# A change to a kernel

A Trainium2 kernel in Tile. Each change is traced through the code before it is run; then its result is given, and at the end why.

## The inputs

From the reference program:

~~~python
D_MODEL = 1024
BATCH = 1
SEQ = 512
DEPTH = 2
DEC_BATCH = 8
DEC_SEQ = 1
PAST_LEN = 1024
PAGE_SIZE = 128
N_A_LAYERS = DEPTH // 2
N_B_LAYERS = DEPTH - N_A_LAYERS
HG_HEADS = 8
HG_DK = D_MODEL // HG_HEADS
HG_DV = D_MODEL // HG_HEADS
HG_CHUNK = 64
N_Q_HEADS = 16
N_KV_HEADS = 4
GROUP = N_Q_HEADS // N_KV_HEADS
HEAD_DIM = D_MODEL // N_Q_HEADS
WINDOW = 128
D_FF = 4 * D_MODEL
ROPE_THETA = 10000.0
EPS = 1e-6
ATTN_SCALE = 1.0 / math.sqrt(HEAD_DIM)
kernel_name = "yoco_hgrn2_swa_sink_decoder_step"
F32 = jnp.float32
_drawn_inputs = setup_inputs
def setup_inputs(seed: int = 0) -> dict:
    key = jax.random.key(seed)
    ks = jax.random.split(key, 32)
    n = lambda k, shape, s: jax.random.normal(k, shape, dtype=F32) * s
    D = D_MODEL
    return {
        "x_prompt": n(ks[0], (BATCH, SEQ, D), 1.0),
        "x_sample": n(ks[1], (DEC_BATCH, DEC_SEQ, D), 1.0),
        "c_prompt": n(ks[2], (BATCH, D), 1.0),
        "c_sample": n(ks[3], (DEC_BATCH, D), 1.0),
        "state_hgrn": n(ks[4], (N_A_LAYERS, DEC_BATCH, HG_HEADS, HG_DK, HG_DV), 0.3),
        "cache_k": n(ks[5], (DEC_BATCH, WINDOW, N_KV_HEADS, HEAD_DIM), 1.0),
        "cache_v": n(ks[6], (DEC_BATCH, WINDOW, N_KV_HEADS, HEAD_DIM), 1.0),
        "w_ada": n(ks[7], (DEPTH, D, 6 * D), 0.5 * D ** -0.5),
        "b_ada": n(ks[8], (DEPTH, 6 * D), 0.02),
        "norm1_g": 1.0 + n(ks[9], (DEPTH, D), 0.02),
        "norm2_g": 1.0 + n(ks[10], (DEPTH, D), 0.02),
        "hg_w_in": n(ks[11], (N_A_LAYERS, D, 4 * D), D ** -0.5),
        "hg_w_out": n(ks[12], (N_A_LAYERS, D, D), D ** -0.5),
        "hg_lower_bounds": n(ks[13], (N_A_LAYERS, D), 0.1),
        "hg_gn_g": 1.0 + n(ks[14], (N_A_LAYERS, HG_DV), 0.02),
        "kv_w_ada": n(ks[15], (D, 2 * D), 0.5 * D ** -0.5),
        "kv_b_ada": n(ks[16], (2 * D,), 0.02),
        "kv_norm_g": 1.0 + n(ks[17], (D,), 0.02),
        "w_kv": n(ks[18], (D, 2 * N_KV_HEADS * HEAD_DIM), D ** -0.5),
        "k_norm_g": 1.0 + n(ks[19], (HEAD_DIM,), 0.02),
        "w_q": n(ks[20], (N_B_LAYERS, D, N_Q_HEADS * HEAD_DIM), D ** -0.5),
        "q_norm_g": 1.0 + n(ks[21], (N_B_LAYERS, HEAD_DIM), 0.02),
        "sinks": n(ks[22], (N_B_LAYERS, N_Q_HEADS), 0.5),
        "w_o": n(ks[23], (N_B_LAYERS, N_Q_HEADS * HEAD_DIM, D), (N_Q_HEADS * HEAD_DIM) ** -0.5),
        "w_up": n(ks[24], (DEPTH, D, D_FF), D ** -0.5),
        "w_down": n(ks[25], (DEPTH, D_FF, D), D_FF ** -0.5),
    }
def setup_inputs(seed=0):
    import zlib
    import numpy as np
    out = dict(_drawn_inputs(seed))
    spreads = {}
    factors = {'norm1_g': 2.794,
     'norm2_g': 4.55,
     'hg_gn_g': 8.0,
     'kv_norm_g': 8.929,
     'k_norm_g': 7.855,
     'q_norm_g': 64.0,
     'sinks': 64.0,
     'kv_b_ada': 2.837}
    for name, (base, spread) in spreads.items():
        noise = np.random.default_rng([zlib.crc32(name.encode()), seed]).standard_normal(out[name].shape)
        drawn = base * np.exp(spread * noise) if base else spread * noise
        out[name] = __import__('jax').numpy.asarray(drawn.astype(out[name].dtype))
    for name, factor in factors.items():
        out[name] = (out[name] * factor).astype(out[name].dtype)
    return out
~~~

## The kernel

This version passes the check below.

~~~python
from contextlib import ExitStack
import concourse.bass as bass
import concourse.tile as tile
from concourse import mybir
from concourse.masks import make_identity
from concourse._compat import with_exitstack
F32 = mybir.dt.float32
F32R = mybir.dt.float32r
U32 = mybir.dt.uint32
AF = mybir.ActivationFunctionType
ALU = mybir.AluOpType
AX = mybir.AxisListType
P = 128
D = 1024
KT = D // P
L = 512
NS = 8
T = L + NS
HEADS = 8
NB = L // P
FF = 4096
NQ, NKV, HD = 16, 4, 64
GROUP = NQ // NKV
EPS = 1e-6
SCALE = 0.125
LEVELS = (1, 2, 4, 8, 16)
WB = 4
PRIO = 400
HALVES = ((0, 256), (256, 520))
SH1, SC1, G1, SH2, SC2, G2 = range(6)
KVSH, KVSC = 12, 13
def _ap(base, offset, dims):
    return bass.AP(base.tensor, base.offset + offset, [list(base.ap[0])] + [list(d) for d in dims])
@with_exitstack
def yoco_kernel(ctx: ExitStack, tc: tile.TileContext, I, O, dbg=None):
    nc = tc.nc
    pe, dve, act, pool, sp = nc.tensor, nc.vector, nc.scalar, nc.gpsimd, nc.sync
    def open_pool(stack, name, bufs=1, psum=False):
        if psum:
            return stack.enter_context(tc.tile_pool(name=name, bufs=bufs, space=bass.MemoryType.PSUM))
        return stack.enter_context(tc.tile_pool(name=name, bufs=bufs))
    cst = open_pool(ctx, "cst")
    wp = open_pool(ctx, "wp", 2)
    actp = open_pool(ctx, "actp")
    tmp = open_pool(ctx, "tmp", 4)
    adas = {}
    mmp = open_pool(ctx, "mmp", 4, psum=True)
    psp = open_pool(ctx, "psp", 4, psum=True)
    def ps():
        return psp.tile([P, 512], F32, name="ps")
    def mmt():
        return mmp.tile([P, 512], F32, name="mm")
    def dump(name, ap):
        if dbg is not None and name in dbg:
            sp.dma_start(out=dbg[name], in_=ap)
    ident = cst.tile([P, P], F32, name="ident")
    make_identity(nc, ident)
    ones = cst.tile([P, P], F32, name="ones")
    pool.memset(ones, 1.0)
    X = cst.tile([P, KT, T], F32, name="X")
    MOD = cst.tile([P, 14, KT, 9], F32, name="MOD")
    cT = cst.tile([P, KT, 32], F32, name="cT")
    BT = cst.tile([P, 112], F32, name="BT")
    GT = cst.tile([P, 49], F32, name="GT")
    lbt = cst.tile([P, 2, KT], F32, name="lbt")
    acc = cst.tile([P, 5 * P], F32, name="acc")
    pool.memset(acc[:, T:], 0.0)
    pool.memset(cT, 0.0)
    expo = cst.tile([P, 8], F32, name="expo")
    pool.memset(expo, -0.5)
    N1 = [GT[:, 8 * l:8 * l + 8] for l in range(2)]
    N2 = [GT[:, 16 + 8 * l:24 + 8 * l] for l in range(2)]
    KVN = GT[:, 32:40]
    GN = GT[:, 48:49]
    def bc(ap, axis, n):
        a = ap.unsqueeze(axis)
        s = list(a.shape)
        s[axis] = n
        return a.broadcast_to(s)
    def ada(vec, half):
        if vec < 12:
            src = I["w_ada"][vec // 6, :, (vec % 6) * D + half * 512:(vec % 6) * D + half * 512 + 512]
        else:
            src = I["kv_w_ada"][:, (vec - 12) * D + half * 512:(vec - 12) * D + half * 512 + 512]
        src = src.rearrange("(r k p) f -> r p k f", p=P, k=4)
        acc_ps = ps()
        for r in range(2):
            wt = adas["p"].tile([P, 4, 512], F32, name="adaw")
            sp.dma_start(out=wt, in_=src[r])
            for kk in range(4):
                pe.matmul(acc_ps[32 * kk:32 * kk + 32, :], cT[:, 4 * r + kk, :], wt[:, kk, :],
                          start=(r == 0), stop=(r == 1))
        sb = tmp.tile([P, 512], F32, name="adasb", bufs=1)
        act.copy(sb, acc_ps)
        tp = ps()
        for t in range(4):
            pe.transpose(out=tp[:, t * P:(t + 1) * P], in_=sb[:, t * P:(t + 1) * P], identity=ident)
        red = tmp.tile([P, 4, 9], F32, name="adared", bufs=1)
        dve.tensor_reduce(red, tp.rearrange("p (t g j) -> p t j g", t=4, g=4)[:, :, 0:9, :], axis=AX.X, op=ALU.add)
        ks = slice(half * 4, half * 4 + 4)
        b = BT[:, vec * 8 + half * 4:vec * 8 + half * 4 + 4]
        dst = MOD[:, vec, ks, :]
        dve.tensor_tensor(dst, red, bc(b, 2, 9), ALU.add)
        g = {SC1: N1[0], SC2: N2[0], 6 + SC1: N1[1], 6 + SC2: N2[1], KVSC: KVN}.get(vec)
        if g is not None:
            dve.scalar_tensor_tensor(dst, dst, 1.0, bc(g[:, ks], 2, 9), ALU.add, ALU.mult)
    def square_acc(j, h):
        a, b = HALVES[h]
        if j == 0:
            act.activation(acc[:, a:b], X[:, 0, a:b], AF.Square)
        else:
            sq = tmp.tile([P, 264], F32, name="sq", tag="t")
            act.activation(sq[:, 0:b - a], X[:, j, a:b], AF.Square)
            dve.tensor_tensor(acc[:, a:b], acc[:, a:b], sq[:, 0:b - a], ALU.add)
    def rstd_bcast(h):
        a, b = HALVES[h]
        t0, nt = ((0, 2), (2, 3))[h]
        pm = ps()
        for t in range(nt):
            pe.matmul(pm[:, t:t + 1], acc[:, (t0 + t) * P:(t0 + t + 1) * P], ones[:, 0:1], start=True, stop=True)
        rs = tmp.tile([P, 2, 3], F32, name="rs", bufs=2)
        dve.tensor_scalar(rs[:, 0, 0:nt], pm[:, 0:nt], 1.0 / D, EPS, ALU.mult, ALU.add)
        pool.tensor_tensor(rs[:, 1, 0:nt], rs[:, 0, 0:nt], expo[:, 0:nt], ALU.pow)
        dg = tmp.tile([P, 3, P], F32, name="dg", bufs=1)
        dve.tensor_tensor(dg[:, 0:nt], bc(ident, 1, nt), bc(rs[:, 1, 0:nt], 2, P), ALU.mult)
        rb = ps()
        pe.matmul(rb[:, 0:b - a], ones, dg.rearrange("p a b -> p (a b)")[:, 0:b - a], start=True, stop=True)
        return rb[:, 0:b - a]
    def split_into(dst_hi, dst_lo, src, lo_eng=None):
        act.copy(dst_hi, src)
        (lo_eng or dve).tensor_tensor(dst_lo, src, dst_hi.bitcast(F32), ALU.subtract)
    def modulate(A, rb, h, va, vb):
        a = HALVES[h][0]
        for j in range(KT):
            t = tmp.tile([P, 264], F32, name="h0", tag="t")[:, 0:256]
            dve.scalar_tensor_tensor(t, X[:, j, a:a + 256], MOD[:, va, j, 8:9], rb[:, 0:256], ALU.mult, ALU.mult)
            hi = A[:, 0, j, a:a + 256]
            act.activation(hi, t, AF.Identity, bias=MOD[:, vb, j, 8:9])
            dve.scalar_tensor_tensor(A[:, 1, j, a:a + 256], t, MOD[:, vb, j, 8:9], hi.bitcast(F32),
                                     ALU.add, ALU.subtract)
            if h and j == 0:
                hs = tmp.tile([P, KT, NS], F32, name="hs", bufs=1)
                dve.tensor_tensor(hs, X[:, :, L:T], MOD[:, va, :, 0:NS], ALU.mult)
                dve.tensor_tensor(hs, hs, bc(rb[:, 256:264], 1, KT), ALU.mult)
                dve.tensor_tensor(hs, hs, MOD[:, vb, :, 0:NS], ALU.add)
                split_into(A[:, 0, :, L:T], A[:, 1, :, L:T], hs)
    def new_A():
        return actp.tile([P, 2, KT, T], F32R, name="A")
    def load_w(src):
        nk, cols = src.shape[0] // P, src.shape[1]
        raw = wp.tile([P, 2048], F32, name="wraw")[:, 0:nk * cols].rearrange("p (k f) -> p k f", k=nk)
        sp.dma_start(out=raw, in_=src.rearrange("(k p) f -> p k f", p=P))
        return raw
    def split_w(raw, lo_eng=None):
        nk, cols = raw.shape[1], raw.shape[2]
        w = wp.tile([P, 2, 1024], F32R, name="wsp", bufs=WB)[:, :, 0:nk * cols]
        w = w.rearrange("p s (k f) -> p s k f", k=nk)
        split_into(w[:, 0], w[:, 1], raw, lo_eng)
        return w
    def mm_half(w, A, h, k0=0):
        a, b = HALVES[h]
        nk = w.shape[2]
        m = mmt()
        for k in range(nk):
            for wi, ai in ((0, 0), (0, 1), (1, 0)):
                pe.matmul(m[:, 0:b - a], w[:, wi, k, :], A[:, ai, k0 + k, a:b],
                          start=(k == 0 and wi == 0 and ai == 0), stop=(k == nk - 1 and wi == 1))
        return m[:, 0:b - a]
    def residual(m, j, h, vg):
        a = HALVES[h][0]
        xv = X[:, j, a:a + 256]
        dve.scalar_tensor_tensor(xv, m[:, 0:256], MOD[:, vg, j, 8:9], xv, ALU.mult, ALU.add)
        if h:
            t = tmp.tile([P, NS], F32, name="xst")
            dve.tensor_tensor(t, m[:, 256:264], MOD[:, vg, j, 0:NS], ALU.mult)
            dve.tensor_tensor(X[:, j, L:T], X[:, j, L:T], t, ALU.add)
    def project(wsrc, A, vg, k0=0, nk=KT, by_half=False, lo_eng=None, after=None):
        for hs in (((0,), (1,)) if by_half else ((0, 1),)):
            for s in range(4):
                raw = load_w(wsrc[k0 * P:(k0 + nk) * P, s * 256:(s + 1) * 256])
                for f in range(2):
                    w = split_w(raw[:, :, f * P:(f + 1) * P], lo_eng)
                    for h in hs:
                        residual(mm_half(w, A, h, k0), 2 * s + f, h, vg)
                        if after:
                            after(2 * s + f, h)
    def mlp(l, A, up, fill, after):
        U = {}
        def up_chunk(c):
            u = up.tile([P, 2, KT, T], F32R, name="u")
            for s in range(4):
                raw = load_w(I["w_up"][l, :, c * D + s * 256:c * D + (s + 1) * 256])
                for f in range(2):
                    w = split_w(raw[:, :, f * P:(f + 1) * P])
                    j = 2 * s + f
                    for h in range(2):
                        a, b = HALVES[h]
                        m = mm_half(w, A, h)
                        r = tmp.tile([P, 264], F32, name="rl", tag="t")[:, 0:b - a]
                        act.activation(r, m, AF.Relu)
                        dve.tensor_tensor(r, r, r, ALU.mult)
                        split_into(u[:, 0, j, a:b], u[:, 1, j, a:b], r)
                if fill:
                    ada(*fill.pop(0))
            U[c] = u
        def down_chunk(c):
            project(I["w_down"][l, c * D:(c + 1) * D, :], U.pop(c), 6 * l + G2, by_half=(c == 3 and l == 0),
                    after=after if c == 3 else None)
        up_chunk(0)
        for c in range(1, 4):
            up_chunk(c)
            down_chunk(c - 1)
        down_chunk(3)
    stA = ctx.enter_context(ExitStack())
    adas["p"] = open_pool(stA, "adaA", 1)
    with ExitStack() as st:
        sup = open_pool(st, "sup")
        keep = adas["p"]
        adas["p"] = open_pool(st, "adaS", 5)
        C = sup.tile([72, P], F32, name="C")
        sp.dma_start(out=C[0:64, :], in_=I["c_sample"].rearrange("j (k p) -> (j k) p", p=P))
        sp.dma_start(out=C[64:72, :], in_=I["c_prompt"].rearrange("j (k p) -> (j k) p", p=P))
        sig = sup.tile([72, P], F32, name="sig")
        act.activation(sig, C, AF.Sigmoid)
        dve.tensor_tensor(sig, sig, C, ALU.mult)
        p0 = ps()
        pe.transpose(out=p0[:, 0:72], in_=sig, identity=ident[0:72, 0:72])
        dve.tensor_copy(cT[:, :, 0:9], p0[:, 0:72].rearrange("p (j k) -> p k j", k=KT))
        BR = sup.tile([112, P], F32, name="BR")
        sp.dma_start(out=BR[0:96, :], in_=I["b_ada"].rearrange("l (r p) -> (l r) p", p=P))
        sp.dma_start(out=BR[96:112, :], in_=I["kv_b_ada"].rearrange("(r p) -> r p", p=P))
        GR = sup.tile([49, P], F32, name="GR")
        for r0, n in ((0, "norm1_g"), (16, "norm2_g"), (40, "hg_lower_bounds"), (48, "hg_gn_g")):
            src = I[n].rearrange("l (r p) -> (l r) p", p=P)
            sp.dma_start(out=GR[r0:r0 + src.shape[0], :], in_=src)
        sp.dma_start(out=GR[32:40, :], in_=I["kv_norm_g"].rearrange("(r p) -> r p", p=P))
        p1 = ps()
        pe.transpose(out=p1[:, 0:112], in_=BR, identity=ident[0:112, 0:112])
        pe.transpose(out=p1[:, 112:161], in_=GR, identity=ident[0:49, 0:49])
        dve.tensor_copy(BT, p1[:, 0:112])
        dve.tensor_copy(GT, p1[:, 112:161])
        for v in (SH1, SC1):
            ada(v, 0)
        xs = sup.tile([NS, D], F32, name="xs")
        sp.dma_start(out=xs, in_=I["x_sample"].rearrange("b t d -> (b t) d"))
        xt = sup.tile([P, NB, D], F32, name="xt")
        for n in range(NB):
            sp.dma_start(out=xt[:, n, :], in_=I["x_prompt"][0, n * P:(n + 1) * P, :])
        p2 = ps()
        for j in range(KT):
            pe.transpose(out=p2[:, j * NS:(j + 1) * NS], in_=xs[:, j * P:(j + 1) * P], identity=ident[0:NS, 0:NS])
        dve.tensor_copy(X[:, :, L:T], p2[:, 0:64].rearrange("p (j s) -> p j s", s=NS))
        for j in range(KT):
            pj = ps()
            for n in range(NB):
                pe.transpose(out=pj[:, n * P:(n + 1) * P], in_=xt[:, n, j * P:(j + 1) * P], identity=ident)
            dve.tensor_copy(X[:, j, 0:L], pj)
            for h in range(2):
                square_acc(j, h)
        for v in (SH1, SC1):
            ada(v, 1)
        lraw = GT[:, 40:48]
        lm = sup.tile([P, 4, KT], F32, name="lm")
        dve.tensor_copy(lm[:, 0], lraw)
        dve.tensor_tensor(lm[:, 1], lraw, lm[:, 0], ALU.subtract)
        act.activation(lm[:, 1], lm[:, 1], AF.Exp)
        dve.reciprocal(lm[:, 2], lm[:, 1])
        dve.tensor_tensor(lm[:, 3], lm[:, 1], lm[:, 2], ALU.mult)
        dve.tensor_tensor(lbt[:, 0], lm[:, 3], lm[:, 3], ALU.subtract)
        dve.tensor_scalar(lbt[:, 1], lbt[:, 0], -1.0, 1.0, ALU.mult, ALU.add)
        adas["p"] = keep
    A = new_A()
    for h in range(2):
        modulate(A, rstd_bcast(h), h, SC1, SH1)
    dump("X0", X)
    with ExitStack() as st:
        hg = open_pool(st, "hg")
        hg2 = open_pool(st, "hg2", 2)
        o32 = hg.tile([P, HEADS, T], F32, name="o32")
        masks = hg.tile([P, len(LEVELS), P], F32, name="masks")
        sp.dma_start(out=masks, in_=I["hg_masks"].rearrange("l s t -> s l t"))
        masks_u = masks.bitcast(U32)
        dlt = hg.tile([P, 10], F32, name="dlt")
        sp.dma_start(out=dlt, in_=I["hg_delta"])
        smps = [hg.tile([P, 3, 4, 32], F32, name=f"smp{i}") for i in range(2)]
        for t in smps:
            pool.memset(t, 0.0)
        fss = [hg.tile([P, 2, NS], F32, name=f"fs{i}") for i in range(2)]
        win = I["hg_w_in"][0]
        def proj(grp, head, act_A):
            w = split_w(load_w(win[:, grp * D + head * P:grp * D + (head + 1) * P]), pool)
            for h in range(2):
                yield HALVES[h], mm_half(w, act_A, h)
        def proj_head(hd):
            KQ = hg2.tile([P, 2, T], F32, name="KQ")
            E = hg2.tile([P, 2, T], F32, name="E")
            V = hg2.tile([P, T], F32, name="V")
            pool.memset(E[:, 0, 0:L], 1.0)
            for (a, b), m in proj(1, hd, A):
                with tc.high_priority(offset=PRIO):
                    s = hg2.tile([P, 264], F32, name="sg")[:, 0:b - a]
                    act.activation(s, m, AF.Sigmoid)
                    dve.tensor_scalar(E[:, 1, a:b], s, lbt[:, 1, hd:hd + 1], lbt[:, 0, hd:hd + 1], ALU.mult, ALU.add)
                    dve.tensor_scalar(KQ[:, 0, a:b], E[:, 1, a:b], -1.0, 1.0, ALU.mult, ALU.add)
            for (a, b), m in proj(0, hd, A):
                with tc.high_priority(offset=PRIO):
                    s = hg2.tile([P, 264], F32, name="sg")[:, 0:b - a]
                    act.activation(s, m, AF.Sigmoid)
                    dve.tensor_tensor(KQ[:, 1, a:b], m, s, ALU.mult)
            for (a, b), m in proj(2, hd, A):
                with tc.high_priority(offset=PRIO):
                    act.copy(V[:, a:b], m)
            i, smp, fs = hd % 2, smps[hd // 2 % 2], fss[hd // 2 % 2]
            pool.tensor_copy(smp[:, 0:2, i, 0:NS], KQ[:, :, L:T])
            pool.tensor_copy(smp[:, 2, i, 0:NS], V[:, L:T])
            pool.tensor_copy(fs[:, i, :], E[:, 1, L:T])
            return KQ, E, V
        def gram(lhs, rhs):
            g = ps()
            for c in range(NB):
                pe.matmul(g[:, c * P:(c + 1) * P], lhs[:, c * P:(c + 1) * P], rhs[:, c * P:(c + 1) * P],
                          start=True, stop=True)
            return g.rearrange("p (c t) -> p c t", c=NB)
        def scan_head(h, KQ, E, V):
            att = hg2.tile([P, NB, P], F32, name="att")
            vT = ps()
            for c in range(NB):
                pe.transpose(out=vT[:, c * P:(c + 1) * P], in_=V[:, c * P:(c + 1) * P], identity=ident)
            vts = hg2.tile([P, L], F32, name="vts", bufs=1)
            act.copy(vts, vT)
            g = gram(KQ[:, 0, :], KQ[:, 1, :])
            dve.tensor_tensor(att, g, bc(ident, 1, NB), ALU.mult)
            big = {}
            for li, m in enumerate((1, 2, 4, 8, 16, 32, 64)):
                nb = L // (2 * m)
                dims = [[2 * m, nb], [T + m, 2], [1, m]]
                QK = hg2.tile([P, L], F32, name="QK", bufs=3)
                dve.tensor_tensor(_ap(QK, 0, [[2 * m, nb], [m, 2], [1, m]]), _ap(KQ, 0, dims), _ap(E, 0, dims), ALU.mult)
                tot = _ap(E, T + 2 * m - 1, [[2 * m, nb], [-m, 2], [0, m]])
                dve.tensor_tensor(_ap(E, 0, dims), _ap(E, 0, dims), tot, ALU.mult)
                if m <= 16:
                    g = gram(QK, QK)
                    dve.copy_predicated(att, bc(masks_u[:, li, :], 1, NB), g)
                else:
                    big[m] = QK
            g = ps()
            for c in range(NB):
                q = big[64][:, c * P:(c + 1) * P]
                pe.matmul(g[0:64, c * 64:(c + 1) * 64], q[:, 0:64], q[:, 64:128], start=True, stop=True)
            for c in range(NB):
                for b in range(2):
                    q = big[32][:, c * P + 64 * b:c * P + 64 * b + 64]
                    pe.matmul(g[64 * b:64 * b + 32, 256 + c * 32:256 + (c + 1) * 32], q[:, 0:32], q[:, 32:64],
                              start=True, stop=True)
            act.copy(att[0:64, :, 64:128], g[0:64, 0:256].rearrange("p (c t) -> p c t", c=NB))
            for b in range(2):
                act.copy(att[64 * b:64 * b + 32, :, 64 * b + 32:64 * b + 64],
                         g[64 * b:64 * b + 32, 256:384].rearrange("p (c t) -> p c t", c=NB))
            dve.tensor_tensor(KQ[:, :, 0:L], KQ[:, :, 0:L], E[:, :, 0:L], ALU.mult)
            kT = ps()
            for c in range(NB):
                pe.transpose(out=kT[:, c * P:(c + 1) * P], in_=KQ[:, 0, c * P:(c + 1) * P], identity=ident)
            kts = hg2.tile([P, L], F32, name="kts", bufs=1)
            act.copy(kts, kT)
            kv = ps()
            for c in range(NB):
                pe.matmul(kv[:, c * P:(c + 1) * P], kts[:, c * P:(c + 1) * P], vts[:, c * P:(c + 1) * P],
                          start=True, stop=True)
            S = hg2.tile([P, NB, P], F32, name="S", bufs=1)
            act.copy(S[:, 0], kv[:, 0:P])
            for c in range(1, NB):
                dve.scalar_tensor_tensor(S[:, c], S[:, c - 1], E[:, 1, c * P + P - 1:c * P + P], kv[:, c * P:(c + 1) * P],
                                         ALU.mult, ALU.add)
            sp.dma_start(out=O["hg_p"][0, 0, h], in_=S[:, NB - 1])
            po = ps()
            for c in range(NB):
                cs = slice(c * P, (c + 1) * P)
                pe.matmul(po[:, cs], att[:, c, :], vts[:, cs], start=True, stop=(c == 0))
                if c:
                    pe.matmul(po[:, cs], KQ[:, 1, cs], S[:, c - 1], start=False, stop=True)
            sq = hg2.tile([P, NB, P], F32, name="osq", bufs=1)
            act.activation(sq, po.rearrange("p (c v) -> p c v", c=NB), AF.Square)
            ms = hg2.tile([P, NB], F32, name="oms")
            dve.tensor_reduce(ms, sq, axis=AX.X, op=ALU.add)
            dve.tensor_scalar(ms, ms, 1.0 / P, EPS, ALU.mult, ALU.add)
            pool.tensor_tensor(ms, ms, expo[:, 0:NB], ALU.pow)
            dve.tensor_tensor(sq, po.rearrange("p (c v) -> p c v", c=NB), bc(ms, 2, P), ALU.mult)
            pt = ps()
            for c in range(NB):
                pe.transpose(out=pt[:, c * P:(c + 1) * P], in_=sq[:, c, :], identity=ident)
            act.activation(o32[:, h, 0:L], pt, AF.Copy, scale=GN)
        def sample_pair(p):
            smp, fs = smps[p % 2], fss[p % 2]
            S = hg.tile([P, 2, NS, P], F32, name="Ss")
            for i in range(2):
                sp.dma_start(out=S[:, i], in_=I["state_hgrn"][0, :, 2 * p + i].rearrange("b d v -> d b v"))
            tp = ps()
            pe.transpose(out=tp[:, 0:P], in_=smp[:, 0].rearrange("p a b -> p (a b)"), identity=ident)
            pe.transpose(out=tp[:, P:2 * P], in_=smp[:, 2].rearrange("p a b -> p (a b)"), identity=ident)
            kT = hg2.tile([P, 2, P], F32, name="skT", bufs=1)
            dve.tensor_tensor(kT, bc(tp[:, 0:P], 1, 2), bc(dlt[:, 8:10], 2, P), ALU.mult)
            vx = hg2.tile([P, NS, P], F32, name="vx", bufs=1)
            dve.tensor_tensor(vx, bc(tp[:, P:2 * P], 1, NS), bc(dlt[:, 0:8], 2, P), ALU.mult)
            for i in range(2):
                pool.tensor_tensor(S[:, i], S[:, i], bc(fs[:, i], 2, P), ALU.mult)
                for b in range(2):
                    kv = ps()
                    pe.matmul(kv, kT[:, i, :], vx[:, 4 * b:4 * b + 4, :], start=True, stop=True)
                    sv = S[:, i, 4 * b:4 * b + 4, :]
                    dve.tensor_tensor(sv, sv, kv.rearrange("p (b v) -> p b v", b=4), ALU.add)
                sp.dma_start(out=O["hg_s"][0, :, 2 * p + i].rearrange("b d v -> d b v"), in_=S[:, i])
            oo = hg2.tile([P, NS, P], F32, name="vx", bufs=1)[0:64]
            for b in range(2):
                po = ps()
                for i in range(2):
                    pe.matmul(po[32 * i:32 * i + 32, :], smp[:, 1, i, :], S[:, i, 4 * b:4 * b + 4, :], start=True, stop=True)
                dve.tensor_tensor(oo[:, 4 * b:4 * b + 4, :], po[0:64, :].rearrange("p (b v) -> p b v", b=4),
                                  bc(dlt[0:64, 4 * b:4 * b + 4], 2, P), ALU.mult)
            od = hg2.tile([64, P], F32, name="od", bufs=1)
            dve.tensor_reduce(od, oo.rearrange("p b v -> p v b"), axis=AX.X, op=ALU.add)
            sq = hg2.tile([64, P], F32, name="odq", bufs=1)
            ms = hg2.tile([64, 1], F32, name="odm")
            act.activation(sq, od, AF.Square, accum_out=ms)
            dve.tensor_scalar(ms, ms, 1.0 / P, EPS, ALU.mult, ALU.add)
            pool.tensor_tensor(ms, ms, expo[0:64, 0:1], ALU.pow)
            dve.tensor_scalar(od, od, ms, None, ALU.mult)
            pt = ps()
            pe.transpose(out=pt[:, 0:64], in_=od, identity=ident[0:64, 0:64])
            act.activation(o32[:, 2 * p:2 * p + 2, L:T], pt[:, 0:64].rearrange("p (i r) -> p i r", i=2)[:, :, 0:NS],
                           AF.Copy, scale=GN)
        fillA = [(v, h) for v in (G1, SH2, SC2) for h in range(2)]
        for hd in range(HEADS):
            c = proj_head(hd)
            scan_head(hd, *c)
            if hd % 2:
                sample_pair(hd // 2)
            if hd > 1:
                ada(*fillA.pop(0))
        dump("o32", o32)
        for hd in range(HEADS):
            for (a, b), m in proj(3, hd, A):
                s = hg2.tile([P, 264], F32, name="sg")[:, 0:b - a]
                act.activation(s, m, AF.Sigmoid)
                dve.tensor_tensor(s, m, s, ALU.mult)
                pool.tensor_tensor(o32[:, hd, a:b], o32[:, hd, a:b], s, ALU.mult)
        A = new_A()
        for j in range(HEADS):
            split_into(A[:, 0, j, :], A[:, 1, j, :], o32[:, j, :])
        project(I["hg_w_out"][0], A, G1, by_half=True, after=square_acc)
    stA.close()
    dump("X1", X)
    with ExitStack() as st:
        up = open_pool(st, "up0", 2)
        adas["p"] = open_pool(st, "adaB", 2)
        A = new_A()
        for h in range(2):
            modulate(A, rstd_bcast(h), h, SC2, SH2)
        fill = [(v, h) for v in (G2, KVSC, KVSH, 6 + SC1, 6 + SH1, 6 + G1, 6 + SC2, 6 + SH2) for h in range(2)]
        mlp(0, A, up, fill, square_acc)
        for h in range(2):
            ada(6 + G2, h)
    dump("X2", X)
    with ExitStack() as st:
        at = open_pool(st, "at")
        at2 = open_pool(st, "at2", 2)
        A = new_A()
        A2 = at.tile([P, 2, KT, T], F32R, name="A2")
        for h in range(2):
            rb = rstd_bcast(h)
            modulate(A, rb, h, KVSC, KVSH)
            modulate(A2, rb, h, 6 + SC1, 6 + SH1)
        rope = at.tile([P, 2, 2, 5, HD], F32, name="rope")
        sp.dma_start(out=rope[:, 0], in_=I["rope"].rearrange("c (n p) d -> p c n d", p=P))
        amask = at.tile([P, 3, P], F32, name="amask")
        sp.dma_start(out=amask, in_=I["att_masks"].rearrange("c s t -> s c t"))
        gkq = at.tile([P, 2, HD], F32, name="gkq")
        sp.dma_start(out=gkq[:, 0], in_=I["k_norm_g"].partition_broadcast(P))
        sp.dma_start(out=gkq[:, 1], in_=I["q_norm_g"][0].partition_broadcast(P))
        snk = at.tile([P, NQ], F32, name="snk")
        sp.dma_start(out=snk, in_=I["sinks"][0].partition_broadcast(P))
        H2 = HD // 2
        for c in (1, 0):
            g = gkq[:, c]
            pool.tensor_tensor(rope[:, c, 0], rope[:, 0, 0], bc(g, 1, 5), ALU.mult)
            for z in range(2):
                pool.tensor_tensor(rope[:, c, 1, :, z * H2:(z + 1) * H2], rope[:, 0, 1, :, z * H2:(z + 1) * H2],
                                   bc(g[:, (1 - z) * H2:(2 - z) * H2], 1, 5), ALU.mult)
        def head_rms(src, nr, tag):
            s3 = src.rearrange("p (h d) -> p h d", d=HD)
            sq = at2.tile([P, 256], F32, name="hsq", bufs=1)
            sqv = sq[0:nr].rearrange("p (h d) -> p h d", d=HD)
            act.activation(sqv, s3, AF.Square)
            ms = at2.tile([P, 4], F32, name=tag, bufs=4)
            m = ms[0:nr]
            dve.tensor_reduce(m, sqv, axis=AX.X, op=ALU.add)
            dve.tensor_scalar(m, m, 1.0 / HD, EPS, ALU.mult, ALU.add)
            pool.tensor_tensor(m, m, expo[0:nr, 0:4], ALU.pow)
            return m
        def rotate(src, nr, which, n, dst):
            s3 = src.rearrange("p (h d) -> p h d", d=HD)
            sw = at2.tile([P, 256], F32, name="hsw", bufs=1)[0:nr]
            dve.tensor_tensor(sw.rearrange("p (h c d) -> p h c d", c=2, d=H2),
                              _ap(src, H2, [[HD, 4], [-H2, 2], [1, H2]]),
                              bc(rope[0:nr, which, 1, n].rearrange("p (c d) -> p c d", c=2), 1, 4), ALU.mult)
            dve.tensor_tensor(dst, s3, bc(rope[0:nr, which, 0, n], 1, 4), ALU.mult)
            pool.tensor_tensor(dst, dst, sw.rearrange("p (h d) -> p h d", d=HD), ALU.add)
        def load_tok_w(src):
            raw = load_w(src)
            return [split_w(raw[:, 4 * q:4 * q + 4]) for q in range(2)]
        def tok_proj(A, w, n):
            nr = P if n < NB else NS
            cs = slice(n * P, n * P + nr)
            m = ps()
            for k in range(KT):
                for ai, wi in ((0, 0), (0, 1), (1, 0)):
                    pe.matmul(m[0:nr, 0:256], A[:, ai, k, cs], w[k // 4][:, wi, k % 4, :],
                              start=(k == 0 and ai == 0 and wi == 0), stop=(k == KT - 1 and ai == 1))
            return m[0:nr, 0:256]
        Kt = at.tile([P, 5, NKV, HD], F32, name="Kt")
        Vt = at.tile([P, 5, NKV, HD], F32, name="Vt")
        for half in range(2):
            w = load_tok_w(I["w_kv"][:, half * 256:(half + 1) * 256])
            for n in range(5):
                nr = P if n < NB else NS
                m = tok_proj(A, w, n)
                if half:
                    act.copy(Vt[0:nr, n], m.rearrange("p (h d) -> p h d", d=HD))
                else:
                    rs = head_rms(m, nr, "krs")
                    rotate(m, nr, 0, n, Kt[0:nr, n])
                    pool.tensor_tensor(Kt[0:nr, n], Kt[0:nr, n], bc(rs, 2, HD), ALU.mult)
        sp.dma_start(out=O["k_p"][0], in_=Kt[:, 3])
        sp.dma_start(out=O["v_p"][0], in_=Vt[:, 3])
        dump("Kt", Kt)
        dump("Vt", Vt)
        A = new_A()
        kzs = [at.tile([P, 2, 2, L], F32R, name=f"kz{i}") for i in range(2)]
        for kz in kzs:
            pool.memset(kz.bitcast(F32), 0.0)
        def keys(kvh):
            kz = kzs[kvh % 2]
            tp = ps()
            for n in range(NB):
                kd = at2.tile([P, 2, HD], F32, name="kd", bufs=1)
                pool.tensor_copy(kd, bc(Kt[:, n, kvh], 1, 2))
                pe.transpose(out=tp[:, n * P:(n + 1) * P], in_=kd.rearrange("p a d -> p (a d)"), identity=ident)
            for e in range(2):
                r = slice(64 * e, 64 * e + 64)
                split_into(kz[r, 0, e], kz[r, 1, e], tp[r, :])
        def queries(kvh, n, w):
            m = tok_proj(A2, w, n)
            rs = head_rms(m, P, "qrs")
            qt = at2.tile([P, GROUP, HD], F32, name="qt")
            rotate(m, P, 1, n, qt)
            return rs, qt
        def scores(kvh, n, rs, qt):
            kz = kzs[kvh % 2]
            tp = ps()
            for hp in range(2):
                pe.transpose(out=tp[:, hp * P:(hp + 1) * P], in_=qt[:, 2 * hp:2 * hp + 2].rearrange("p a d -> p (a d)"),
                             identity=ident)
            qT = at2.tile([P, 2, 256], F32R, name="qT")
            split_into(qT[:, 0], qT[:, 1], tp[:, 0:256])
            sc = at2.tile([P, GROUP, P], F32, name="sc")
            k0 = max(0, n - 1) * P
            wd = (n + 1) * P - k0
            for hp in range(2):
                gv = mmt()[:, 0:2 * wd].rearrange("p (e t) -> p e t", e=2)
                for i, (qi, ki) in enumerate(((0, 0), (0, 1), (1, 0))):
                    pe.matmul(gv, qT[:, qi, hp * P:(hp + 1) * P], kz[:, ki, :, k0:k0 + wd],
                              start=(i == 0), stop=(i == 2))
                sv = sc[:, 2 * hp:2 * hp + 2, :]
                if n:
                    act.copy(sv, gv[:, :, P:2 * P])
                    dve.copy_predicated(sv, bc(amask[:, 0].bitcast(U32), 1, 2), gv[:, :, 0:P])
                else:
                    dve.tensor_tensor(sv, gv, bc(amask[:, 2], 1, 2), ALU.add)
            hs = slice(GROUP * kvh, GROUP * (kvh + 1))
            mx = at2.tile([P, 5, GROUP], F32, name="mx", bufs=3)
            dve.tensor_scalar(mx[:, 4], rs, SCALE, None, ALU.mult)
            dve.reduce_max(mx[:, 0], sc, axis=AX.X)
            dve.tensor_tensor(mx[:, 0], mx[:, 0], mx[:, 4], ALU.mult)
            dve.tensor_tensor(mx[:, 0], mx[:, 0], snk[:, hs], ALU.max)
            dve.tensor_scalar(mx[:, 1], mx[:, 0], -1.0, None, ALU.mult)
            dve.tensor_tensor(mx[:, 2], snk[:, hs], mx[:, 0], ALU.subtract)
            act.activation(mx[:, 2], mx[:, 2], AF.Exp)
            for h in range(GROUP):
                act.activation(sc[:, h], sc[:, h], AF.Exp, scale=mx[:, 4, h:h + 1], bias=mx[:, 1, h:h + 1],
                               accum_out=mx[:, 3, h:h + 1])
            dve.tensor_tensor(mx[:, 3], mx[:, 3], mx[:, 2], ALU.add)
            dve.reciprocal(mx[:, 3], mx[:, 3])
            pool.tensor_tensor(sc, sc, bc(mx[:, 3], 2, P), ALU.mult)
            return sc
        def values(kvh, n, sc):
            pt = ps()
            for h in range(GROUP):
                pe.transpose(out=pt[:, h * P:(h + 1) * P], in_=sc[:, h], identity=ident)
            ptv = pt.rearrange("p (h t) -> p h t", h=GROUP)
            pc = at2.tile([P, 2, GROUP, P], F32, name="pc")
            dve.tensor_tensor(pc[:, 1], ptv, bc(amask[:, 1], 1, GROUP), ALU.mult)
            if n:
                dve.tensor_tensor(pc[:, 0], ptv, pc[:, 1], ALU.subtract)
            po = ps()
            for e in range(2):
                for b in ((0, 1) if n else (1,)):
                    pe.matmul(po[64 * e:64 * e + 64, 0:256], Vt[:, n - 1 + b, kvh, :], pc[:, b, e::2, :],
                              start=(b == 0 or n == 0), stop=(b == 1))
            pov = po[:, 0:256].rearrange("p (g t) -> p g t", g=2)
            ts = slice(n * P, (n + 1) * P)
            split_into(A[:, 0, 2 * kvh:2 * kvh + 2, ts], A[:, 1, 2 * kvh:2 * kvh + 2, ts], pov)
        qz = at.tile([P, NS, 32], F32, name="qz")
        pool.memset(qz, 0.0)
        snks = at.tile([P, 2], F32, name="snks")
        pool.memset(snks, 0.0)
        for b4 in range(4):
            sp.dma_start(out=snks[32 * b4:32 * b4 + 8, :], in_=I["sinks"][0].rearrange("(v r) -> r v", r=8))
        def sample_attention(kvp, qs):
            hs = slice(2 * kvp, 2 * kvp + 2)
            def window(cache, new, out):
                dst = at.tile([P, NS, P], F32, name="win")
                sp.dma_start(out=dst[0:P - 1].rearrange("p b (h d) -> p b h d", h=2),
                             in_=I[cache].rearrange("b j h d -> j b h d")[1:P, :, hs])
                sp.dma_start(out=dst[P - 1:P], in_=new[0:NS, 4, hs].rearrange("p h d -> p (h d)"))
                sp.dma_start(out=O[out].rearrange("b j h d -> j b h d")[:, :, hs],
                             in_=dst.rearrange("p b (h d) -> p b h d", h=2))
                return dst
            Ks = window("cache_k", Kt, "k_s")
            tp = ps()
            for g in range(GROUP):
                pe.transpose(out=tp[:, g * NS:(g + 1) * NS], in_=qs[:, g].rearrange("p c d -> p (c d)"),
                             identity=ident[0:NS, 0:NS])
            for c in range(2):
                r = slice(64 * c, 64 * c + 64)
                act.copy(qz[r, :, 4 * c:4 * c + 4], tp[r, 0:32].rearrange("p (g b) -> p b g", b=NS))
            sc = at2.tile([P, 4, P], F32, name="sc")[:, 0:2]
            g = ps()
            for bq in range(2):
                kT = ps()
                for b4 in range(4):
                    pe.transpose(out=kT[:, b4 * P:(b4 + 1) * P], in_=Ks[:, 4 * bq + b4, :], identity=ident)
                kTs = at2.tile([P, 4, P], F32, name="sc")
                act.copy(kTs, kT.rearrange("p (b t) -> p b t", b=4))
                for b4 in range(4):
                    pe.matmul(g[32 * b4:32 * b4 + 32, bq * P:(bq + 1) * P], qz[:, 4 * bq + b4, :], kTs[:, b4, :],
                              start=True, stop=True)
            act.copy(sc, g[:, 0:2 * P].rearrange("p (s t) -> p s t", s=2))
            mx = at2.tile([P, 4, 2], F32, name="smx")
            sk = snks[:, kvp:kvp + 1].broadcast_to([P, 2])
            dve.reduce_max(mx[:, 0], sc, axis=AX.X)
            dve.scalar_tensor_tensor(mx[:, 0], mx[:, 0], SCALE, sk, ALU.mult, ALU.max)
            dve.tensor_scalar(mx[:, 1], mx[:, 0], -1.0, None, ALU.mult)
            dve.tensor_tensor(mx[:, 2], sk, mx[:, 0], ALU.subtract)
            act.activation(mx[:, 2], mx[:, 2], AF.Exp)
            for h in range(2):
                act.activation(sc[:, h], sc[:, h], AF.Exp, scale=SCALE, bias=mx[:, 1, h:h + 1],
                               accum_out=mx[:, 3, h:h + 1])
            dve.tensor_tensor(mx[:, 3], mx[:, 3], mx[:, 2], ALU.add)
            dve.reciprocal(mx[:, 3], mx[:, 3])
            dve.tensor_tensor(sc, sc, bc(mx[:, 3], 2, P), ALU.mult)
            pt = ps()
            for h in range(2):
                pe.transpose(out=pt[:, h * P:(h + 1) * P], in_=sc[:, h], identity=ident)
            Vs = window("cache_v", Vt, "v_s")
            pts = at2.tile([P, 4, P], F32, name="sc")[:, 0:2]
            act.copy(pts, pt[:, 0:2 * P].rearrange("p (s t) -> p s t", s=2))
            po = ps()
            pov = po[:, 0:32].rearrange("p (f b) -> p f b", b=NS)
            for b in range(NS):
                for c in range(2):
                    col = 32 * (b % 4) + 4 * c
                    for e in range(2):
                        pe.matmul(pov[64 * e:64 * e + 64, 2 * c:2 * c + 2, b], Vs[:, b, c * HD:(c + 1) * HD],
                                  pts[:, b // 4, col + e:col + 4:2], start=True, stop=True)
            fs = slice(4 * kvp, 4 * kvp + 4)
            split_into(A[:, 0, fs, L:T], A[:, 1, fs, L:T], pov)
        def sample_queries(kvh, w, qs):
            m = tok_proj(A2, w, 4)
            rs = head_rms(m, NS, "qrs")
            t = at2.tile([P, GROUP, HD], F32, name="qt")[0:NS]
            rotate(m, NS, 1, 4, t)
            pool.tensor_tensor(qs[:, :, kvh % 2, :], t, bc(rs, 2, HD), ALU.mult)
        steps = [(kvh, n) for kvh in range(NKV) for n in range(NB)]
        q, p = {}, {}
        for i in range(len(steps) + 2):
            if i < len(steps):
                kvh, n = steps[i]
                if n == 0:
                    w = load_tok_w(I["w_q"][0, :, kvh * 256:(kvh + 1) * 256])
                    keys(kvh)
                    if kvh % 2 == 0:
                        qs = at.tile([NS, GROUP, 2, HD], F32, name="qs")
                q[i] = queries(kvh, n, w)
                if n == NB - 1:
                    sample_queries(kvh, w, qs)
            if 1 <= i <= len(steps):
                p[i - 1] = scores(*steps[i - 1], *q.pop(i - 1))
            if i >= 2:
                values(*steps[i - 2], p.pop(i - 2))
            if i < len(steps) and n == NB - 1 and kvh % 2:
                sample_attention(kvh // 2, qs)
        project(I["w_o"][0], A, 6 + G1, 0, 6)
        project(I["w_o"][0], A, 6 + G1, 6, 2, by_half=True, after=square_acc)
    dump("X3", X)
    with ExitStack() as st:
        up = open_pool(st, "up1", 2)
        yp = open_pool(st, "yp", 2)
        A = new_A()
        for h in range(2):
            modulate(A, rstd_bcast(h), h, 6 + SC2, 6 + SH2)
        ypr = O["y_p"][0].rearrange("(n p) d -> p n d", p=P)
        ysr = O["y_s"].rearrange("b t d -> (b t) d")
        def store(j, h):
            t = ps()
            y = yp.tile([P, 2, P], F32, name="y")
            for n in range(2):
                pe.transpose(out=t[:, n * P:(n + 1) * P], in_=X[:, j, (2 * h + n) * P:(2 * h + n + 1) * P], identity=ident)
            act.copy(y, t[:, 0:256].rearrange("p (n f) -> p n f", n=2))
            sp.dma_start(out=ypr[:, 2 * h:2 * h + 2, j * P:(j + 1) * P], in_=y)
            if h:
                pe.transpose(out=t[0:NS, 256:384], in_=X[:, j, L:T], identity=ident)
                ys = yp.tile([NS, P], F32, name="ys")
                act.copy(ys, t[0:NS, 256:384])
                sp.dma_start(out=ysr[:, j * P:(j + 1) * P], in_=ys)
        mlp(1, A, up, [], store)
_INS = ['x_prompt', 'x_sample', 'c_prompt', 'c_sample', 'state_hgrn', 'cache_k', 'cache_v',
        'w_ada', 'b_ada', 'norm1_g', 'norm2_g', 'hg_w_in', 'hg_w_out', 'hg_lower_bounds', 'hg_gn_g',
        'kv_w_ada', 'kv_b_ada', 'kv_norm_g', 'w_kv', 'k_norm_g', 'w_q', 'q_norm_g', 'sinks', 'w_o',
        'w_up', 'w_down']
_OUTS = [('y_p', (1, 512, 1024)), ('y_s', (8, 1, 1024)), ('hg_p', (1, 1, 8, 128, 128)),
         ('k_p', (1, 128, 4, 64)), ('v_p', (1, 128, 4, 64)), ('hg_s', (1, 8, 8, 128, 128)),
         ('k_s', (8, 128, 4, 64)), ('v_s', (8, 128, 4, 64))]
def _constants():
    import numpy as np
    f = np.float32
    i = np.arange(P)
    masks = np.stack([(i[:, None] // (2 * m) == i[None, :] // (2 * m)) & (i[:, None] % (2 * m) < m)
                      & (i[None, :] % (2 * m) >= m) for m in LEVELS]).astype(f)
    delta = np.zeros((P, 10), f)
    for r in range(P):
        if r % 32 < 8:
            delta[r, r % 32] = 1.0
            if r < 64:
                delta[r, 8 + r // 32] = 1.0
    half = HD // 2
    inv = f(10000.0) ** (-np.arange(half, dtype=f) / f(half))
    pos = np.concatenate([np.arange(L), np.full(P, 1024)]).astype(f)
    ang = pos[:, None] * inv[None, :]
    cos, sin = np.cos(ang), np.sin(ang)
    rope = np.stack([np.concatenate([cos, cos], 1), np.concatenate([-sin, sin], 1)]).astype(f)
    prev = (i[None, :] > i[:, None]).astype(f)
    cur = (i[:, None] <= i[None, :]).astype(f)
    neg = np.where(i[None, :] <= i[:, None], f(0), f(-1e30)).astype(f)
    return {"hg_masks": masks, "hg_delta": delta, "rope": rope, "att_masks": np.stack([prev, cur, neg])}
def kernel(**inputs):
    import numpy as _np
    import concourse.bacc as _bacc
    import concourse.tile as _tile
    from concourse import mybir as _mybir
    from concourse.bass_utils import run_bass_kernel_spmd as _run
    nc = _bacc.Bacc("TRN2", target_bir_lowering=False, num_devices=1)
    arrays, I, O = {}, {}, {}
    data = {n: _np.ascontiguousarray(inputs[n]) for n in _INS}
    data.update(_constants())
    for name, a in data.items():
        arrays[f"in_{name}_dram"] = a
        I[name] = nc.dram_tensor(f"in_{name}_dram", a.shape, _mybir.dt.from_np(a.dtype), kind="ExternalInput").ap()
    for name, shape in _OUTS:
        O[name] = nc.dram_tensor(f"out_{name}_dram", shape, F32, kind="ExternalOutput").ap()
    with _tile.TileContext(nc) as tc:
        yoco_kernel(tc, I, O)
    r = _run(nc, [arrays], core_ids=[0])
    return tuple(r.results[0][f"out_{name}_dram"] for name, _ in _OUTS)
~~~

## The check

Each version is built for the chip and then run in the instruction-level simulator with its race detector on. The run must end, and the outputs must be finite and agree with the reference within bounds. A version can fail by a data race, a semaphore race, a deadlock, NaN or inf, wrong values, a read of memory that it has not written, or a refusal by the build. The simulator fills memory that was never written with NaN and refuses most reads of bytes that still belong to an earlier tile. Tile gives a tile its slot at its first write; tiles of one tag take their slots in the order in which the code first writes them, while other ready work may be reordered; a deadlock over slots is found when the kernel is built.

## Change 1, to the kernel above

~~~diff
--- before.py
+++ after.py
@@ -41,7 +41,6 @@
         return stack.enter_context(tc.tile_pool(name=name, bufs=bufs))
     cst = open_pool(ctx, "cst")
     wp = open_pool(ctx, "wp", 2)
-    actp = open_pool(ctx, "actp")
     tmp = open_pool(ctx, "tmp", 4)
     adas = {}
     mmp = open_pool(ctx, "mmp", 4, psum=True)
@@ -58,6 +57,7 @@
     ones = cst.tile([P, P], F32, name="ones")
     pool.memset(ones, 1.0)
     X = cst.tile([P, KT, T], F32, name="X")
+    A = cst.tile([P, 2, KT, T], F32R, name="A")
     MOD = cst.tile([P, 14, KT, 9], F32, name="MOD")
     cT = cst.tile([P, KT, 32], F32, name="cT")
     BT = cst.tile([P, 112], F32, name="BT")
@@ -144,8 +144,8 @@
                 dve.tensor_tensor(hs, hs, bc(rb[:, 256:264], 1, KT), ALU.mult)
                 dve.tensor_tensor(hs, hs, MOD[:, vb, :, 0:NS], ALU.add)
                 split_into(A[:, 0, :, L:T], A[:, 1, :, L:T], hs)
-    def new_A():
-        return actp.tile([P, 2, KT, T], F32R, name="A")
+    def norm_modulate(h, va, vb):
+        modulate(A, rstd_bcast(h), h, va, vb)
     def load_w(src):
         nk, cols = src.shape[0] // P, src.shape[1]
         raw = wp.tile([P, 2048], F32, name="wraw")[:, 0:nk * cols].rearrange("p (k f) -> p k f", k=nk)
@@ -174,7 +174,7 @@
             t = tmp.tile([P, NS], F32, name="xst")
             dve.tensor_tensor(t, m[:, 256:264], MOD[:, vg, j, 0:NS], ALU.mult)
             dve.tensor_tensor(X[:, j, L:T], X[:, j, L:T], t, ALU.add)
-    def project(wsrc, A, vg, k0=0, nk=KT, by_half=False, lo_eng=None, after=None):
+    def project(wsrc, A, vg, k0=0, nk=KT, by_half=False, lo_eng=None, after=None, done=None):
         for hs in (((0,), (1,)) if by_half else ((0, 1),)):
             for s in range(4):
                 raw = load_w(wsrc[k0 * P:(k0 + nk) * P, s * 256:(s + 1) * 256])
@@ -184,7 +184,9 @@
                         residual(mm_half(w, A, h, k0), 2 * s + f, h, vg)
                         if after:
                             after(2 * s + f, h)
-    def mlp(l, A, up, fill, after):
+            if done:
+                done(hs[-1])
+    def mlp(l, up, fill, after, done=None):
         U = {}
         def up_chunk(c):
             u = up.tile([P, 2, KT, T], F32R, name="u")
@@ -200,12 +202,12 @@
                         act.activation(r, m, AF.Relu)
                         dve.tensor_tensor(r, r, r, ALU.mult)
                         split_into(u[:, 0, j, a:b], u[:, 1, j, a:b], r)
-                if fill:
+                for _ in range(-(-len(fill) // (16 - 4 * c - s))):
                     ada(*fill.pop(0))
             U[c] = u
         def down_chunk(c):
             project(I["w_down"][l, c * D:(c + 1) * D, :], U.pop(c), 6 * l + G2, by_half=(c == 3 and l == 0),
-                    after=after if c == 3 else None)
+                    after=after if c == 3 else None, done=done if c == 3 else None)
         up_chunk(0)
         for c in range(1, 4):
             up_chunk(c)
@@ -269,9 +271,8 @@
         dve.tensor_tensor(lbt[:, 0], lm[:, 3], lm[:, 3], ALU.subtract)
         dve.tensor_scalar(lbt[:, 1], lbt[:, 0], -1.0, 1.0, ALU.mult, ALU.add)
         adas["p"] = keep
-    A = new_A()
     for h in range(2):
-        modulate(A, rstd_bcast(h), h, SC1, SH1)
+        norm_modulate(h, SC1, SH1)
     dump("X0", X)
     with ExitStack() as st:
         hg = open_pool(st, "hg")
@@ -443,32 +444,27 @@
                 act.activation(s, m, AF.Sigmoid)
                 dve.tensor_tensor(s, m, s, ALU.mult)
                 pool.tensor_tensor(o32[:, hd, a:b], o32[:, hd, a:b], s, ALU.mult)
-        A = new_A()
         for j in range(HEADS):
             split_into(A[:, 0, j, :], A[:, 1, j, :], o32[:, j, :])
-        project(I["hg_w_out"][0], A, G1, by_half=True, after=square_acc)
+        project(I["hg_w_out"][0], A, G1, by_half=True, after=square_acc, done=lambda h: norm_modulate(h, SC2, SH2))
     stA.close()
     dump("X1", X)
+    rbs = acc[:, 0:T]
     with ExitStack() as st:
         up = open_pool(st, "up0", 2)
         adas["p"] = open_pool(st, "adaB", 2)
-        A = new_A()
-        for h in range(2):
-            modulate(A, rstd_bcast(h), h, SC2, SH2)
-        fill = [(v, h) for v in (G2, KVSC, KVSH, 6 + SC1, 6 + SH1, 6 + G1, 6 + SC2, 6 + SH2) for h in range(2)]
-        mlp(0, A, up, fill, square_acc)
-        for h in range(2):
-            ada(6 + G2, h)
+        fill = [(v, h) for v in (G2, KVSC, KVSH, 6 + SC1, 6 + SH1, 6 + G1, 6 + SC2, 6 + SH2, 6 + G2) for h in range(2)]
+        def kv_norm(h):
+            a, b = HALVES[h]
+            rb = rstd_bcast(h)
+            act.copy(rbs[:, a:b], rb)
+            modulate(A, rb, h, KVSC, KVSH)
+        mlp(0, up, fill, square_acc, kv_norm)
     dump("X2", X)
     with ExitStack() as st:
         at = open_pool(st, "at")
         at2 = open_pool(st, "at2", 2)
-        A = new_A()
         A2 = at.tile([P, 2, KT, T], F32R, name="A2")
-        for h in range(2):
-            rb = rstd_bcast(h)
-            modulate(A, rb, h, KVSC, KVSH)
-            modulate(A2, rb, h, 6 + SC1, 6 + SH1)
         rope = at.tile([P, 2, 2, 5, HD], F32, name="rope")
         sp.dma_start(out=rope[:, 0], in_=I["rope"].rearrange("c (n p) d -> p c n d", p=P))
         amask = at.tile([P, 3, P], F32, name="amask")
@@ -533,7 +529,8 @@
         sp.dma_start(out=O["v_p"][0], in_=Vt[:, 3])
         dump("Kt", Kt)
         dump("Vt", Vt)
-        A = new_A()
+        for h in range(2):
+            modulate(A2, rbs[:, HALVES[h][0]:HALVES[h][1]], h, 6 + SC1, 6 + SH1)
         kzs = [at.tile([P, 2, 2, L], F32R, name=f"kz{i}") for i in range(2)]
         for kz in kzs:
             pool.memset(kz.bitcast(F32), 0.0)
@@ -699,14 +696,12 @@
             if i < len(steps) and n == NB - 1 and kvh % 2:
                 sample_attention(kvh // 2, qs)
         project(I["w_o"][0], A, 6 + G1, 0, 6)
-        project(I["w_o"][0], A, 6 + G1, 6, 2, by_half=True, after=square_acc)
+        project(I["w_o"][0], A, 6 + G1, 6, 2, by_half=True, after=square_acc,
+                done=lambda h: norm_modulate(h, 6 + SC2, 6 + SH2))
     dump("X3", X)
     with ExitStack() as st:
         up = open_pool(st, "up1", 2)
         yp = open_pool(st, "yp", 2)
-        A = new_A()
-        for h in range(2):
-            modulate(A, rstd_bcast(h), h, 6 + SC2, 6 + SH2)
         ypr = O["y_p"][0].rearrange("(n p) d -> p n d", p=P)
         ysr = O["y_s"].rearrange("b t d -> (b t) d")
         def store(j, h):
@@ -721,7 +716,7 @@
                 ys = yp.tile([NS, P], F32, name="ys")
                 act.copy(ys, t[0:NS, 256:384])
                 sp.dma_start(out=ysr[:, j * P:(j + 1) * P], in_=ys)
-        mlp(1, A, up, [], store)
+        mlp(1, up, [], store)
 _INS = ['x_prompt', 'x_sample', 'c_prompt', 'c_sample', 'state_hgrn', 'cache_k', 'cache_v',
         'w_ada', 'b_ada', 'norm1_g', 'norm2_g', 'hg_w_in', 'hg_w_out', 'hg_lower_bounds', 'hg_gn_g',
         'kv_w_ada', 'kv_b_ada', 'kv_norm_g', 'w_kv', 'k_norm_g', 'w_q', 'q_norm_g', 'sinks', 'w_o',
~~~

### Trace

1. Hunks in order.
 - The `actp` pool goes; `A` becomes one `cst` tile `[P, 2, KT, T]` F32R.
 - `new_A` goes; `norm_modulate(h, va, vb)` closes over that `A`, and touches `acc`, two `ps` banks, and tmp tags `rs`, `dg`, `t`, `hs`.
 - `project` gains `done`, called once per entry of the half loop with `hs[-1]`.
 - `mlp` loses parameter `A` and gains `done`; the fill becomes a counted loop.
 - The first modulate calls `norm_modulate`.
 - The gate stage writes the same `A`; `hg_w_out` gets `done` for SC2/SH2.
 - `rbs = acc[:, 0:T]`; block up0 loses its modulate, `fill` grows to 18, and `kv_norm` is added.
 - The attention block loses the KV and A2 modulates at its head; A2 is modulated after K and V from `rbs`.
 - The `w_o` tail gets `done` for 6+SC2/6+SH2; up1 loses its modulate; the `mlp(1, ...)` call changes.

2. Space. `A` takes 2*8*520*4 = 33280 bytes per partition. The removed pool had one buffer of exactly that shape, open for the whole kernel. `cst` holds it for the whole kernel too, and no other `cst` tile is named `A`. Growth is zero.

3. Names. Is any `A` rebound or undefined? The six `A = new_A()` lines (first modulate, gate, up0, two in attention, up1) are all deleted. `up_chunk` calls `mm_half(w, A, h)` with `mlp` no longer having that parameter, so it reads the enclosing tile. `modulate`, `project`, `mm_half` and `tok_proj` still take `A` as a parameter and are passed the tile. The calls `mlp(0, up, fill, square_acc, kv_norm)` and `mlp(1, up, [], store)` match `(l, up, fill, after, done=None)`. This closes.

4. Gate stage. `proj(3, hd, A)` reads all of `A` for heads 0 to 7, then `split_into(A[:, 0, j, :], A[:, 1, j, :], ...)` overwrites it. Formerly the slot release gave the wait. Now it is a write after reads of one tile, and the reads stand earlier in the code, so the access history orders each write after them. The values read are o32's, not A's, so nothing feeds back.

5. `hg_w_out`, first trip. `hs = (0,)`: s = 0..3, f = 0..1 give j = 0..7; each `mm_half` reads `A[:, ai, k, 0:256]`, `residual` updates `X[:, j, 0:256]`, and `square_acc(j, 0)` adds to `acc[:, 0:256]`. Then `done(0)` runs `rstd_bcast(0)`, with t0 = 0 and nt = 2, reading `acc[:, 0:256]`, all complete. `modulate` with h = 0 writes `A[:, 0:2, j, 0:256]`.
 Does the second trip still need those bytes? `hs = (1,)` reads `A[:, ai, k, 256:520]` only. The column ranges do not meet. The h = 0 matmul reads of 0:256 are earlier in the code and get the wait.

6. Second trip. Residuals fill `X[:, j, 256:512]` and `X[:, j, 512:520]`; `acc[:, 256:520]` is summed. `rstd_bcast(1)` reads three tiles, columns 256:640. Columns 520:640 come from `pool.memset(acc[:, T:], 0.0)`, and nothing else writes them. `modulate` h = 1 writes 256:512, and the `hs` branch writes `A[:, :, :, L:T]`. All 520 columns are rewritten.

7. Modulation vectors for this early call. `fillA` has 3*2 = 6 entries; `hd > 1` pops at hd = 2..7, six times. G1, SH2 and SC2 are written before `hg_w_out`. N2[0] is applied inside `ada`. This closes.

8. Fill count. The expression is the ceiling of len/(16-4c-s), as unary minus binds before `//`. c = 0, s = 0: 18/16 gives 2, leaving 16. s = 1: 16/15 gives 2, leaving 14. s = 2: 14/14 gives 1. s = 3: 13/13 gives 1. A middle trip, c = 2, s = 0: 8 left over 8 gives 1. Last, c = 3, s = 3: 1/1 gives 1. The sum is 2+2+14 = 18, all drained, with no pop from an empty list. With `[]`, 0 // n is 0 and `range(0)` does nothing.
 G2's two halves are popped at c = 0, s = 0, before `down_chunk(0)`. KVSC, KVSH and 6+G2 are written before `down_chunk(3)`. The pool `adaB` is still open for all of them.

9. `kv_norm` in `down_chunk(3)`, l = 0, by_half true. Is `A` still needed by an up projection? `up_chunk(3)` is the last reader and precedes `down_chunk(3)`, whose own operand is `U.pop(3)`. h = 0: after j = 7, `rstd_bcast(0)` reads `acc[:, 0:256]`, and `act.copy(rbs[:, 0:256], rb)` overwrites the same bytes. The copy depends on `rb`, which flows from those reads through `pm`, `rs` and `dg`, so it follows them.
 Then h = 1: does `square_acc(0, 1)` damage the saved half? It writes `acc[:, 256:520]` only. `rstd_bcast(1)` reads 256:640, not the overwritten 0:256. The copy then fills 256:520. `rbs` ends complete for 0:520.
 The copy reads PSUM and writes SBUF on ScalarE, which the Trainium skill's PSUM page permits. ScalarE and VectorE both read bank `rb`; the skill warns that two engines reading one bank and quadrant together collide. Both accesses are to one tile, where the same-bank pair of two engines is serialised by the bank tracker. Closed by that rule.

10. PSUM slots. In `norm_modulate` and `kv_norm`, `pm` then `rb` are taken from `psp`, four buffers. Nothing else takes a `ps` between `rb` and its last read in `modulate`. Matmul outputs of the project come from `mmp`. For tmp tag `t` (4), each tile is consumed within its own trip. `dg` with one buffer: h = 1's waits for h = 0's broadcast matmul, which is earlier work. `rs` with two buffers likewise. Every wait points backwards in the code, so no cycle forms.

11. Attention. K and V call `tok_proj(A, w, n)`, reading `A` as written by `kv_norm`. A2 is first written by the moved modulate. Its first reader is `queries`, later. Does `X` change between? X is written next in `project(I["w_o"]...)`; up0's last residual precedes. MOD 6+SC1 and 6+SH1 came from fill.
 `rbs[:, 0:256]` for h = 0: `modulate` takes `rb[:, 0:256]`, in bounds. For h = 1 the slice is 264 wide, and `rb[:, 256:264]` is columns 512:520, also in bounds. VectorE now has two SBUF inputs, X and acc, both starting at partition 0, so the different-quadrant hang condition is not met. In `hs`, `bc(rb[:, 256:264], 1, KT)` is a stride-0 SBUF read of shape `[P, 8, 8]`, equal to `hs`.

12. Does `values` overwrite `A` before K/V reads end? `split_into(A[:, 0, 2 * kvh:..., ts], ...)` comes after both K/V loops in the code, hence write after read on the tile. Coverage: kvh 0..3 gives rows 0..7, n 0..3 gives 0:512, and `sample_attention` gives rows 0:4 and 4:8 in L:T. No stale KV bytes remain when `w_o` reads.

13. `w_o` tail. The first call reads rows 0:6 for both halves with `done=None`. The second, `k0=6, nk=2`, by half, finishes X 0:256, then `done(0)` rewrites `A[:, :, :, 0:256]`. Half 1 needs rows 6:8, columns 256:520 only. The `acc` rewrite at `square_acc(0, 0)` is after the A2 modulates that read `rbs`. 6+SC2 and 6+SH2 exist. `mlp(1)` then reads a fully written `A`; with by_half false and done None, the new branch is skipped.

14. Arithmetic. The copy to `rbs` is fp32 to fp32, and operation order per value is unchanged, so results should match the earlier version.

15. Weighing. No step left a fault. The riskiest new access is the reuse of `acc` as `rbs` while the other half is still being accumulated. It is closed by `HALVES = ((0, 256), (256, 520))` with `t0, nt = ((0, 2), (2, 3))[h]`, which keep the halves disjoint. Next is the early rewrite of `A` by half, closed by the same ranges in `mm_half`. The forecast is that the version will run to its end and agree with the reference.

Verdict before the run: it passes the check (chance of passing: 93 in 100).

### Result

The version passed the check.

## Why change 1 passed

A near version read memory that it had not written, or went out of bounds:

~~~text
RuntimeError: Attempt to read data for sbuf tensor MOD_79 (id: 10) accessed memory that's uninitialized
~~~

From that version to this one:

~~~diff
--- before.py
+++ after.py
@@ -203,5 +203,5 @@
                         dve.tensor_tensor(r, r, r, ALU.mult)
                         split_into(u[:, 0, j, a:b], u[:, 1, j, a:b], r)
-                if fill:
+                for _ in range(-(-len(fill) // (16 - 4 * c - s))):
                     ada(*fill.pop(0))
             U[c] = u
~~~

The easiest place to break is the count of modulation vectors. The edit deletes the tail loop `ada(6 + G2, h)` and moves its two entries into `fill`, which grows from 16 to 18. `up_chunk` visits its fill line 4 × 4 = 16 times.

With the near version's `if fill:`, each visit pops one entry. 16 are done, and the last two, both halves of `6 + G2`, stay in the list. `MOD[:, 11]` is then never written, and its first readers are the `residual` calls of `mlp(1, ...)`, through `6 * l + G2`. The message names MOD as uninitialized. It does not name the index, so vector 11 is likely, by count the only one missing.

`for _ in range(-(-len(fill) // (16 - 4 * c - s)))` divides what is left by the visits left, rounded up: 2, 2, then 1 fourteen times, 18 in all. At c = 3, s = 3 the divisor is 1, so nothing can remain. For `[]` it runs zero times.

The kernel before change 1 had `if fill:` too. It was protected by 16 entries for 16 visits, plus the separate loop for `6 + G2`. The deciding rule, that every vector must be written before it is read, comes from the check and the message. The count comes from the code.

The trace in hindsight. The forecast was right. Step 8 decided it: ceilings 2, 2, then fourteen ones, which recount to 18, with the list empty at c = 3, s = 3 and no pop for `[]`. Step 15 ranked the reuse of `acc` as `rbs` as the riskiest access, while the near version broke at the fill count closed in step 8. The passing run settles in the simulator the doubts over rewriting `A` by halves, `rbs` overwriting `acc`, and slot order. It does not show chip behaviour for the added ScalarE copy out of PSUM; step 9 rests there on Tile's same-bank serialisation. No step rested on left-out lines.

To carry over. When work is moved from its own loop into a list drained at fixed points, count entries against visits, including the last visit, and find the first reader of whatever the final entries write.
